# One layer: pooling and state-space mixer, then a gated feed-forward block

A Trainium2 kernel in Tile, and a series of changes to it. Each change is traced through the code, then its result is given.

The kernel carries 288 tokens (256 prompt, 32 sample) as feature-major tiles of 128 partitions through a mixer with pooling and state-space parts and then through a feed-forward block. The activations and weights that `mm3` multiplies are split into high and low F32R halves, and it accumulates three products of such halves in PSUM. Matmul accumulators share the five `acc` slots and the three `aux` slots, vector and scalar instructions evacuate them, and vector, scalar and pool instructions convolve, gate and square the results. Near the end the last two output feature tiles are finished in two runs, tokens 128 to 287 first and tokens 0 to 127 second, so that normalising and storing the first run overlaps the matmuls of the second. Recorded reads and writes of tiles order the work, and `tc.keep_in_program_order` fixes the order of selected instructions.

## The inputs

The reference program's inputs, by name, type and shape:

~~~text
x_prompt: float32 [1, 256, 2048]
x_sample: float32 [1, 32, 2048]
cache_pool: float32 [1, 1, 15, 1024]
state_ssd_conv: float32 [1, 1, 3, 2560]
state_ssd: float32 [1, 1, 32, 64, 128]
state_ffn_conv: float32 [1, 1, 2, 11264]
norm_mix_pre: float32 [1, 2048]
w_in: float32 [1, 2048, 5664]
w_pool: float32 [1, 4, 256, 256]
pool_scale: float32 [1, 1024]
ssd_conv_w: float32 [1, 4, 2560]
ssd_conv_b: float32 [1, 2560]
ssd_dt_bias: float32 [1, 32]
ssd_a_log: float32 [1, 32]
ssd_d: float32 [1, 32]
ssd_norm: float32 [1, 2048]
w_out: float32 [1, 3072, 2048]
norm_mix_post: float32 [1, 2048]
norm_ffn_pre: float32 [1, 2048]
w_up: float32 [1, 2048, 11264]
ffn_conv_w: float32 [1, 3, 11264]
ffn_conv_b: float32 [1, 11264]
w_down: float32 [1, 5632, 2048]
norm_ffn_post: float32 [1, 2048]
~~~

## The kernel

This version passes the check below. Parts that the changes do not touch are left out, as marked.

~~~python
from contextlib import ExitStack
import concourse.bass as bass
import concourse.tile as tile
from concourse import mybir
from concourse._compat import with_exitstack
from concourse.masks import make_identity
F32 = mybir.dt.float32
F32R = mybir.dt.float32r
AF = mybir.ActivationFunctionType
ALU = mybir.AluOpType
AX = mybir.AxisListType
PSUM = bass.MemoryType.PSUM
DRAM = bass.MemoryType.DRAM
P = 128
TC = {"schedule_with_timeline_sim": True}
D_MODEL = 2048
NP_ = 256
NS = 32
NT = NP_ + NS
D_POOL = 1024
D_SSD = 2048
CONV = 2560
HEADS = 32
D_FF = 5632
EPS = 1e-6
KD = D_MODEL // P
NX = D_SSD // P
NF = D_FF // P
NXC = CONV // P
NU = D_POOL // P
BLK = ((0, P), (P, P), (NP_, NS))
WINDOWS = (2, 4, 8, 16)
HALF = NF // 2
MW = 416
EVAC = 100
XS_RATE = (0, 0, 0, 1, 0, 1, 0, 1)
Z_RATE = (1, 0, 1, 0, 1, 1, 1, 0)
# ... lines 38 to 63 left out
):
    nc = tc.nc
    act, dve, pool, pe, sp = nc.scalar, nc.vector, nc.gpsimd, nc.tensor, nc.sync
    const = ctx.enter_context(tc.tile_pool(name="const", bufs=1))
    wpool = ctx.enter_context(tc.tile_pool(name="wpool", bufs=4))
    shift = ctx.enter_context(tc.tile_pool(name="shift", bufs=1))
    shift_t = shift.tile([P, 32], F32, name="shift_t")
    apool = ctx.enter_context(tc.tile_pool(name="apool", bufs=16))
    bpool = ctx.enter_context(tc.tile_pool(name="bpool", bufs=20))
    acc_ps = ctx.enter_context(tc.tile_pool(name="acc_ps", bufs=5, space=PSUM))
    aux_ps = ctx.enter_context(tc.tile_pool(name="aux_ps", bufs=3, space=PSUM))
    dram = ctx.enter_context(tc.tile_pool(name="dram", bufs=1, space=DRAM))
    def aux(shape, name):
        return aux_ps.tile(shape, F32, tag="aux", name=name)
    def atile(name):
        return apool.tile([P, 2, NT], F32R, tag="a", name=name)
    def btile(name):
        return bpool.tile([P, NT], F32, tag="b", name=name)
    def split_from(a, src, scale=None):
        if scale is None:
            act.activation(a[:, 0, :], src, AF.Copy)
            dve.tensor_tensor(a[:, 1, :], src, a[:, 0, :].bitcast(F32), op=ALU.subtract)
        else:
            return (
                act.activation(a[:, 0, :], src, AF.Copy, scale=scale),
                dve.scalar_tensor_tensor(
                    a[:, 1, :], src, scale, a[:, 0, :].bitcast(F32), op0=ALU.mult, op1=ALU.subtract
                ),
            )
    def wtile(part, n, nc_):
        t = wpool.tile([P, 1024 + 64], F32R, tag=part, name="w" + part)
        return t[:, 58 : 58 + n * nc_].rearrange("p (k c) -> p k c", k=n)
    ahead = [0]
    def fetch_w(view, kb, nk, c0, nc_):
        raw = wpool.tile([P, nk, nc_], F32, tag="raw", name="raw")
        with tc.high_priority(offset=ahead[0]):
            sp.dma_start(out=raw, in_=view[:, c0 // 256, kb : kb + nk, :nc_])
        return raw
# ... lines 102 to 116 left out
    def mm3(out, wh, wl, a, start, stop):
        pe.matmul(out, wh, a[:, 0, :], start=start, stop=False)
        pe.matmul(out, wh, a[:, 1, :], start=False, stop=False)
        pe.matmul(out, wl, a[:, 0, :], start=False, stop=stop)
    def project(view, groups, acts, ksplit, before=None, done=None, spare=0, hold=()):
        n_all = sum(-(-w // P) for _, w in groups)
        accs = [
            acc_ps.tile([P, NT], F32, tag="acc", name="acc") if m < n_all - spare else aux([P, NT], "acc_x")
# ... lines 125 to 146 left out
    def blocks_out(d, t, src, pool_):
        s = pool_.tile([P, NT], F32, tag="blocks", bufs=1, name="blocks")
        dve.transpose(s, src)
        dv = d[:, t * P : (t + 1) * P].rearrange("(j r) (i f) -> i r j f", r=32, f=32)
        for i in range(4):
            sp.dma_start(out=dv[i], in_=s[32 * i : 32 * (i + 1), :].rearrange("r (j f) -> r j f", f=32))
    K16 = [(0, 8), (8, 8)]
    ident = const.tile([P, P], F32, name="ident")
    make_identity(nc, ident)
    mean = const.tile([P, P], F32, name="mean")
    pool.memset(mean, 1.0 / D_MODEL)
    tri = const.tile([P, P], F32, name="tri")
# ... lines 159 to 162 left out
    eps_t = const.tile([P, 1], F32, name="eps_t")
    pool.memset(eps_t, EPS)
    pool.memset(shift_t, 0.0)
    warm = const.tile([P, 1], F32, name="warm")
    tc.keep_in_program_order(act.activation(warm, eps_t, AF.Copy))
    rec = const.tile([P, 16], F32, name="rec")
    for t in range(16):
        pool.memset(rec[:, t : t + 1], 1.0 / (t + 1))
    NE = 4
    ebuf = []
    for i in range(NE):
        e = const.tile([P, 326], F32, name=f"ebuf{i}")
        pool.memset(e, 0.0)
        ebuf.append(e)
    NB = 60 + 48
    N1 = NB + 100 + 24 + NX
    par1 = const.tile([P, N1], F32, name="par1")
    pc = const.tile([P, 120], F32, name="pc")
    pf = const.tile([P, 6, NF * 2], F32, name="pf")
    hp = const.tile([HEADS, 2], F32, name="hp")
    pah = const.tile([P, 100], F32, name="pah")
    g_ssd = const.tile([P, NX], F32, name="g_ssd")
    g_mix_pre = const.tile([P, KD], F32, name="g0")
    rstd = const.tile([P, NT], F32, tag="spread", bufs=3, name="rstd")
# ... lines 187 to 190 left out
    xin = start.enter_context(tc.tile_pool(name="xin", bufs=1))
    xT = xin.tile([P, KD, NT], F32, name="xT")
    wdt = xin.tile([P, KD, HEADS], F32, name="wdt")
    xsum = xin.tile([P, NT], F32, name="xsum")
    xn = []
    def input_tiles(kb, n):
        sp.dma_start(out=xT[:, kb : kb + n, :], in_=x_in[:, kb : kb + n, :])
    def input_squares(k):
        if k == 0:
            act.activation(xsum, xT[:, k, :], AF.Square)
        else:
            q = xin.tile([P, NT], F32, tag="xsq", bufs=2, name="xsq")
            act.activation(q, xT[:, k, :], AF.Square)
            pool.tensor_tensor(xsum, xsum, q, op=ALU.add)
    def root(o, p_, scale=1.0):
        act.activation(o, p_, AF.Sqrt, bias=eps_t[: p_.shape[0]], scale=scale)
        return dve.reciprocal(o, o)
    def input_rstd():
        p_ = aux([P, NT], "prs")
        pe.matmul(p_, mean, xsum, start=True, stop=True)
        root(rstd, p_)
    act.dma_start(out=g_mix_pre, in_=g0_in)
    input_tiles(0, 1)
    first = [acc_ps.tile([P, NT], F32, tag="acc", name="acc") if m < 5 else aux([P, NT], "acc_x") for m in range(6)]
    chunks = ((0, 1), (1, 1)) + tuple((k, 2) for k in range(2, KD, 2))
    x_with = {0: (1, 1), 1: (2, 2), 2: (4, 2), 4: (6, 3), 6: (9, 3), 8: (12, 4)}
    for kb, n in chunks:
        raw = wpool.tile([P, n, 768], F32, tag="raw", name="raw")
# ... lines 219 to 247 left out
    sel4 = const.tile([P, HEADS], F32, name="sel4")
# ... lines 249 to 255 left out
    v4 = const.tile([P, NT], F32, tag="spread", bufs=3, name="v4")
# ... lines 257 to 264 left out
    O_Z, O_X = D_POOL, D_POOL + D_SSD
    mixer = ExitStack()
    mp = mixer.enter_context(tc.tile_pool(name="mixer", bufs=1))
    scan_one = mp.tile([HEADS, NT], F32, name="scan_one")
# ... lines 269 to 272 left out
    sc_stage = const.tile([P, 2, 3, NXC], F32, name="sc_stage")
    np_stage = const.tile([P, 2, 15, NU], F32, name="np_stage")
# ... lines 275 to 279 left out
    more = [mp.tile([P, 326], F32, name=f"ebuf{NE + i}") for i in range(2)]
    for e in more:
        pool.memset(e, 0.0)
    def conv_in(i, p_):
        e = (ebuf + more)[n_conv[0] % (NE + 2)]
        n_conv[0] += 1
        with tc.high_priority(offset=EVAC):
            dve.tensor_tensor(e[:, 3:259], p_[:, :NP_], rstd[:, :NP_], op=ALU.mult)
            dve.tensor_tensor(e[:, 262:294], p_[:, NP_:], rstd[:, NP_:], op=ALU.mult)
        pool.tensor_copy(e[:, 259:262], hist_c[:, :, i])
        return e
    def conv_out(i, e, out):
# ... lines 292 to 294 left out
        c = mp.tile([P, 291], F32, tag="conv", bufs=2, name="conv")
# ... lines 296 to 300 left out
        th = mp.tile([P, 291], F32, tag="tanh", bufs=2, name="tanh")
# ... lines 302 to 304 left out
    v = mp.tile([HEADS, NT], F32, tag="z", bufs=4, name="v")
# ... lines 306 to 308 left out
    def htile(name, n=NT, tag=None):
        return mp.tile([HEADS, n], F32, tag=tag or name, name=name, bufs={"z": 4}.get(tag, 2) if tag else 1)
# ... lines 311 to 333 left out
    g = mp.tile([HEADS, 2, MW], F32, tag="m", bufs=2, name="g")[:, 0, :]
# ... lines 335 to 343 left out
    g_d = dram.tile([HEADS, MW], F32, name="g_d")
# ... lines 345 to 349 left out
    tok = mp.tile([P, 3, 2, HEADS], F32, name="tok")
    tokd = const.tile([P, 3, HEADS], F32, name="tokd")
# ... lines 352 to 365 left out
    b_d = dram.tile([NT, 2 * P], F32, name="b_d")
    cbt = mp.tile([P, 2, MW], F32, name="cbt")
# ... lines 368 to 379 left out
    elast = const.tile([P, HEADS + 32], F32, name="elast")
    def ssd_four(q):
        c = slice(2 * P * q, 2 * P * q + 2 * P)
        gb = mp.tile([P, 4, MW], F32, tag="gb", bufs=2, name="gb")
        sp.dma_start(out=gb, in_=g_d[4 * q : 4 * q + 4, :].unsqueeze(0).broadcast_to([P, 4, MW]))
        h0t = mp.tile([P, 2 * P], F32, tag="h0t", bufs=2, name="h0t")
        sp.dma_start(out=h0t, in_=state_ssd[:, c])
        xw = mp.tile([P, 3, 2 * P], F32, tag="xw", bufs=2, name="xw")
        sp.dma_start(out=xw[:, 0:2, :], in_=xs_d[:NP_, c].rearrange("(b p) c -> p b c", p=P))
        sp.dma_start(out=xw[:, 2, :], in_=xs_d[NT - P :, c])
        ce = mp.tile([P, 4, NS], F32, tag="ce", bufs=2, name="ce")
# ... lines 391 to 397 left out
        m = mp.tile([P, 4, MW], F32, tag="m", bufs=2, name="m")
# ... lines 399 to 408 left out
        for k in range(4):
            for j in range(4):
# ... lines 411 to 416 left out
                elif k == 2:
                    pe.matmul(y[:, 256:], xw[:, 2, c], m[:, j, 384:], start=True, stop=False)
                else:
                    pe.matmul(y[:, 256:], h0t[:, c], ce[:, j, :], start=False, stop=True)
        for i in range(2):
            t = 2 * q + i
            dve.scalar_tensor_tensor(xs[t], xs[t], dcol[:, t : t + 1], ys[i], op0=ALU.mult, op1=ALU.add)
    def gate_rstd(t):
        p_ = aux([P, NT], "psum_g")
        pe.matmul(p_, mean, gsum[t], start=True, stop=True)
        o = const.tile([P, NT], F32, tag="spread", bufs=3, name="rg")
        root(o, p_, 0.5)
        return o
    def sq_add(accum, src, pool_, first_):
        if first_:
            act.activation(accum, src, AF.Square)
        else:
            q = pool_.tile([P, NT], F32, tag="sq", bufs=2, name="sq")
            act.activation(q, src, AF.Square)
            pool.tensor_tensor(accum, accum, q, op=ALU.add)
    gsum = [mp.tile([P, NT], F32, tag="gsum", bufs=2, name="gsum") for _ in range(2)]
    zs = {}
    def gate_in(t, p_):
        z = mp.tile([P, NT], F32, tag="z", bufs=4, name="z")
        with tc.high_priority(offset=EVAC):
            dve.tensor_tensor(z, p_, rstd, op=ALU.mult)
        zs[t] = z
    def gate_silu(t):
        th = mp.tile([P, NT], F32, tag="tanh", bufs=2, name="tanh_z")
        act.activation(th, zs[t], AF.Tanh, scale=0.5)
        dve.scalar_tensor_tensor(zs[t], th, 1.0, zs[t], op0=ALU.add, op1=ALU.mult)
    def gate_mul(t):
        dve.tensor_tensor(xs[t], xs[t], zs[t], op=ALU.mult)
        sq_add(gsum[t // 8], xs[t], mp, t % 8 == 0)
    def xs_evac(i, ps):
        for j in range(2):
            xs_in[2 * i + j] = conv_in(2 * i + j, ps[j])
    def xs_conv(i):
        for j in range(2):
            o = btile("xs")
            conv_out(2 * i + j, xs_in[2 * i + j], o)
            blocks_out(xs_d, 2 * i + j, o, mp)
            xs.append(o)
    xs_d = dram.tile([NT, D_SSD], F32, name="xs_d")
    xs_evac(0, first[4:6])
# ... lines 462 to 465 left out
    def run_fours(n):
        for _ in range(n):
            if fours and 2 * fours[0] + 1 < len(xs):
                q = fours.pop(0)
                ssd_four(q)
                done[0] = 2 * q + 1
    def run_gates():
        while gates and gates[0] in zs and gates[0] <= done[0]:
            gate_mul(gates.pop(0))
    for i in range(1, NX // 2):
# ... lines 476 to 479 left out
    for i in range(NX // 2):
# ... lines 481 to 489 left out
        if i == 4:
            assert gates[0] >= 8
            rg.append(gate_rstd(0))
        if i > 4:
            for t in range(3 * i - 15, min(8, 3 * i - 12)):
                dve.tensor_tensor(xs[t], xs[t], rg[0], op=ALU.mult)
    run_fours(NX)
    run_gates()
    assert not gates and not fours
    ups = [project(win, [(768, 256)], xn, K16)]
    rg.append(gate_rstd(1))
    mixer.close()
    outp = ExitStack()
    op_ = outp.enter_context(tc.tile_pool(name="outp", bufs=1))
    mixp = {}
    for i in (6, 7, 4, 5, 2, 3, 0, 1):
        mixp[i] = op_.tile([P, 2, NT], F32R, name=f"mixp{i}")
    xT = op_.tile([P, KD, NT], F32, name="xT2")
    msum = op_.tile([P, NT], F32, name="msum")
    btok = op_.tile([P, 2, 3, P], F32, name="btok")
    msq = [op_.tile([P, NT], F32, name=f"msq{m}") for m in range(2)]
    xsum = op_.tile([P, NT], F32, name="xsum")
    poolp = ExitStack()
    up_ = poolp.enter_context(tc.tile_pool(name="poolp", bufs=1))
    ubuf = []
    for i in range(4):
        e = up_.tile([P, 350], F32, name=f"ubuf{i}")
        pool.memset(e, 0.0)
        ubuf.append(e)
    uin = {}
    mix = [None] * (NU + NX)
    n_u = [0]
    u_of = {}
    def pool_in(i, p_):
        u = u_of[i] = ubuf[n_u[0] % 4]
        n_u[0] += 1
        with tc.high_priority(offset=EVAC):
            dve.tensor_tensor(u[:, 15:271], p_[:, :NP_], rstd[:, :NP_], op=ALU.mult)
            dve.tensor_tensor(u[:, 286:318], p_[:, NP_:], rstd[:, NP_:], op=ALU.mult)
        pool.tensor_copy(u[:, 271:286], hist_u[:, :, i])
    def pool_tile(i):
# ... lines 531 to 536 left out
        while k < w:
            s = up_.tile([P, 318], F32, tag="win", bufs=3, name="win")
            dve.tensor_tensor(s[:, 2 * k - 1 :], cur[:, 2 * k - 1 : 318], cur[:, k - 1 : 318 - k], op=ALU.add)
            cur, k = s, 2 * k
        dve.scalar_tensor_tensor(
            cur[:, 15 : 14 + w], cur[:, 15 : 14 + w], float(w), rec[:, : w - 1], op0=ALU.mult, op1=ALU.mult
        )
        d = up_.tile([P, NT], F32, tag="dpool", bufs=2, name="dpool")
        dve.scalar_tensor_tensor(d[:, :NP_], cur[:, 15:271], 1.0 / w, u[:, 15:271], op0=ALU.mult, op1=ALU.subtract)
        dve.scalar_tensor_tensor(d[:, NP_:], cur[:, 286:318], 1.0 / w, u[:, 286:318], op0=ALU.mult, op1=ALU.subtract)
        a = up_.tile([P, 2, NT], F32R, tag="du", bufs=4, name="du")
        split_from(a, d)
        uin[i] = a
    def pool_group(i):
        raw = fetch_w(w_pool, 0, 2, 256 * i, 256)
        wq = split_w(raw, 0, 2, 256)[0]
        for j in range(2):
            o = acc_ps.tile([P, NT], F32, tag="acc", name="acc")
            c = slice(j * P, (j + 1) * P)
            for k, hi, lo in wq:
                mm3(o, hi[:, c], lo[:, c], uin[2 * i + k], k == 0, k == 1)
            a = mixp[2 * i + j]
            split_from(a, o, p_scale[:, 2 * i + j : 2 * i + j + 1])
            mix[2 * i + j] = a
    for n, i in enumerate((3, 2, 1, 0)):
        ps = ups.pop() if n == 0 else project(win, [(256 * i, 256)], xn, K16)
        for j in range(2):
            pool_in(2 * i + j, ps[j])
# ... lines 565 to 578 left out
    x1 = []
    p_m = aux([P, NT], "psum_m")
    last_sq = []
    def mix_out(p_):
        m = len(x1)
        o = btile("mg")
        if m < KD - 2:
            sq_add(msum, p_, op_, m == 0)
        else:
            q = msq[m - KD + 2]
            with tc.high_priority(offset=400):
                act.activation(q, p_, AF.Square)
            last_sq.append(q)
        if m == KD - 2:
            pe.matmul(p_m, mean, q, start=False, stop=False)
        act.activation(o, p_, AF.Copy, scale=g_mix_post[:, m : m + 1])
        x1.append(o)
    for gi in range(2):
        c = slice(gi * P, (gi + 1) * P)
        sp.dma_start(out=btok[:, gi, 0:2, :], in_=b_d[:NP_, c].rearrange("(b p) c -> p b c", p=P))
        sp.dma_start(out=btok[:, gi, 2, :], in_=b_d[NT - P :, c])
    stp = []
    def state_in(j):
        if not stp:
            poolp.close()
            stp.append(outp.enter_context(tc.tile_pool(name="stp", bufs=1)))
        x = stp[0].tile([P, 3, 512], F32, tag="sx", bufs=2, name="sx")
        h = stp[0].tile([P, 512], F32, tag="sh", bufs=2, name="sh")
        c = slice(512 * j, 512 * j + 512)
        pool.dma_start(out=x[:, 0:2, :], in_=xs_d[:NP_, c].rearrange("(b p) c -> p b c", p=P))
        pool.dma_start(out=x[:, 2, :], in_=xs_d[NT - P :, c])
        pool.dma_start(out=h, in_=state_ssd[:, c])
# ... lines 611 to 616 left out
    def state_p(j, x, h, pin=False):
        st = acc_ps.tile([P, 512], F32, tag="acc", name="pst")
        for b in range(2):
            ins = pe.matmul(st, btok[:, j // 2, b, :], x[:, b, :], start=b == 0, stop=b == 1)
            if pin:
                tc.keep_in_program_order(ins)
        ho = stp[0].tile([P, 512], F32, tag="ho", bufs=2, name="ho")
        act.activation(ho, st, AF.Copy)
        sp.dma_start(out=new_ssd_p[:, 512 * j : 512 * j + 512], in_=ho)
    def state_s(j, x, h, pin=False):
        st = acc_ps.tile([P, 512], F32, tag="acc", name="psts")
        ins = pe.matmul(st, btok[:, j // 2, 2, :], x[:, 2, :], start=True, stop=True)
        if pin:
            tc.keep_in_program_order(ins)
        ho = stp[0].tile([P, 512], F32, tag="ho", bufs=2, name="hos")
        act.activation(ho, st, AF.Copy)
        pool.tensor_tensor(ho, ho, h, op=ALU.add)
        sp.dma_start(out=new_ssd_s[:, 512 * j : 512 * j + 512], in_=ho)
    late_in = {}
    def mix_before(g):
        def hook(kb, n):
            if g == 0 and kb == 0:
                pool_group(0)
            if g == 7 and kb == 0:
                pe.matmul(p_m, mean, msum, start=True, stop=False)
        return hook
    for grp in ((0, 1), (2,), (3,), (4,), (5,), (6,), (7,)):
        project(
            wov, [(256 * c, 256) for c in grp], mix, [(8, 8), (16, 8), (0, 8)],
            mix_before(grp[0]), lambda m, p_: mix_out(p_),
        )
        if 2 <= grp[0] < 4:
# ... lines 649 to 653 left out
        if grp[0] == 0:
            sp.dma_start(out=xT, in_=x_in)
            act.dma_start(out=new_sconv, in_=sc_stage)
            act.dma_start(out=new_pool, in_=np_stage)
    state_s(3, *late_in[3], pin=True)
    tc.keep_in_program_order(pe.matmul(p_m, mean, last_sq[1], start=False, stop=True))
    state_p(3, *late_in[3], pin=True)
    state_s(2, *late_in[2], pin=True)
    state_p(2, *late_in[2], pin=True)
    rm = const.tile([P, NT], F32, tag="spread", bufs=3, name="rm")
    tc.keep_in_program_order(root(rm, p_m))
    hn = []
    up1 = [(aux([P, NT], "acc_x") if m in (3, 4) else acc_ps.tile([P, NT], F32, tag="acc", name="acc")) for m in range(7)]
    raws = {}
    def residual(t):
        tc.keep_in_program_order(dve.tensor_tensor(x1[t], x1[t], rm, op=ALU.mult))
        tc.keep_in_program_order(dve.tensor_tensor(x1[t], x1[t], xT[:, t, :], op=ALU.add))
    residual(0)
    for k in range(KD):
        if k % 2 == 0:
            raw = wpool.tile([P, 2, 896], F32, tag="raw", name="raw")
            with tc.high_priority(offset=ahead[0]):
                sp.dma_start(out=raw, in_=w_up1[:, k : k + 2, :])
        if k + 1 < KD:
            residual(k + 1)
        a = atile("hn")
        hi = act.activation(a[:, 0, :], x1[k], AF.Copy, scale=g_ffn_pre[:, k : k + 1])
        lo = dve.scalar_tensor_tensor(
            a[:, 1, :], x1[k], g_ffn_pre[:, k : k + 1], a[:, 0, :].bitcast(F32), op0=ALU.mult, op1=ALU.subtract
        )
        tc.keep_in_program_order(lo)
        if k == 0:
            act.activation(xsum, x1[k], AF.Square)
        else:
            q = op_.tile([P, NT], F32, tag="sq", bufs=2, name="sq")
            act.activation(q, x1[k], AF.Square)
            pool.tensor_tensor(xsum, xsum, q, op=ALU.add)
        hn.append(a)
        whi, wlo = wtile("hi", 1, 896)[:, 0, :], wtile("lo", 1, 896)[:, 0, :]
        with ExitStack() as order:
            order.enter_context(tc.high_priority(offset=ahead[0]))
            if k > 1:
                order.enter_context(tc.issue_after(hi.ins))
                order.enter_context(tc.issue_after(lo.ins))
            act.activation(whi, raw[:, k % 2, :], AF.Copy)
            dve.tensor_tensor(wlo, raw[:, k % 2, :], whi.bitcast(F32), op=ALU.subtract)
        for m in range(7):
            c = slice(m * P, (m + 1) * P)
            mm3(up1[m], whi[:, c], wlo[:, c], a, k == 0, k == KD - 1)
            if k == KD - 1 and m == 1:
                p_ = aux([P, NT], "psum_t")
                r2 = const.tile([P, NT], F32, tag="spread", bufs=3, name="r2")
                with tc.high_priority(offset=1000):
                    pe.matmul(p_, mean, xsum, start=True, stop=True)
                    root(r2, p_)
    x1d = dram.tile([NT, D_MODEL], F32, name="x1d")
    outp.close()
    ffn = ExitStack()
    fp = ffn.enter_context(tc.tile_pool(name="ffn", bufs=1))
    wuv, wdv = w_up, w_down
    fc_stage = fp.tile([P, 8 * NF + 48], F32, name="fc_stage")[:, : 8 * NF].rearrange("p (s r t) -> p s r t", s=2, r=2)
    nconv = [0]
    def fconv(i, p_):
        e = ebuf[nconv[0] % NE]
        nconv[0] += 1
        pool.tensor_copy(e[:, 258:260], pf[:, 4:6, i])
        with tc.high_priority(offset=EVAC):
            dve.tensor_tensor(e[:, 2:258], p_[:, :NP_], r2[:, :NP_], op=ALU.mult)
            dve.tensor_tensor(e[:, 260:292], p_[:, NP_:], r2[:, NP_:], op=ALU.mult)
        pool.tensor_copy(
            fc_stage[:, :, :, i], e[:, 256:324].rearrange("p (s c) -> p s c", c=34)[:, :, 0:2]
        )
        c = fp.tile([P, 290], F32, tag="fc", bufs=6, name="fc")
        act.activation(c, e[:, 0:290], AF.Identity, bias=pf[:, 3, i : i + 1], scale=pf[:, 0, i : i + 1])
        for r_ in range(1, 3):
            dve.scalar_tensor_tensor(c, e[:, r_ : r_ + 290], pf[:, r_, i : i + 1], c, op0=ALU.mult, op1=ALU.add)
        return c
    f = []
    def finish_pair(cg, cv):
        act.activation(cg, cg, AF.Silu)
        fr = fp.tile([P, NT], F32, tag="fr", bufs=2, name="fr")
        dve.tensor_tensor(fr[:, :NP_], cg[:, :NP_], cv[:, :NP_], op=ALU.mult)
        dve.tensor_tensor(fr[:, NP_:], cg[:, 258:], cv[:, 258:], op=ALU.mult)
        a = fp.tile([P, 2, NT], F32R, tag="fa", bufs=23, name="fa")
        split_from(a, fr)
        f.append(a)
    conv_ = {}
    def up(kind, j, view=None):
        def out(m, p_):
            conv_[kind, j + m] = fconv(kind * NF + j + m, p_)
        project(*((view, [(0, P)]) if view is not None else (wuv, [(kind * (D_FF - 512) + j * P - 512, 256)])), hn, K16, done=out)
    def up_half(lo_, hi_):
        for j in range(lo_, hi_, 2):
            if j == 0:
                for m, (kind, t) in enumerate(((0, 0), (0, 1), (1, 0), (1, 1))):
                    conv_[kind, t] = fconv(kind * NF + t, up1[m])
            elif j == 2:
                for m, (kind, t) in enumerate(((0, 2), (0, 3), (1, 2))):
                    conv_[kind, t] = fconv(kind * NF + t, up1[4 + m])
                up(1, 3, w_up2)
            else:
                up(0, j)
                up(1, j)
            for t in range(j - 6, j - 4) if 4 < j < KD + 6 else ():
                blocks_out(x1d, t, x1[t], fp)
            for q in range(j, j + 2):
                finish_pair(conv_.pop((0, q)), conv_.pop((1, q)))
    part = []
    up_half(0, HALF)
    for m in range(0, KD, 2):
        for p_ in project(wdv[:, :, 0:HALF, :], [(m * P, 256)], f[:HALF], [(0, 8), (8, 8), (16, 6)]):
            o = btile("part")
            act.activation(o, p_, AF.Copy)
            part.append(o)
    up_half(HALF, NF)
    sp.dma_start(out=new_fconv, in_=fc_stage)
    f2 = f[HALF:]
    fsum = fp.tile([P, NT], F32, tag="fc", bufs=6, name="fsum")
    tc.keep_in_program_order(act.activation(warm, eps_t, AF.Sqrt))
    xr = []
    for q in range(4):
        for b in range(2):
            t = apool.tile([P, 512], F32, tag="a", name="xr")
            sp.dma_start(out=t, in_=x1d[b * P : (b + 1) * P, 512 * q : 512 * (q + 1)])
            xr.append(t)
    xr_s = apool.tile([P, 512], F32, tag="a", name="xr_s")
    for q in range(4):
        sp.dma_start(out=xr_s[NS * q : NS * (q + 1), :], in_=x1d[NP_:NT, 512 * q : 512 * (q + 1)])
    ft = [apool.tile([P, 512], F32, tag="a", name="ft") for _ in range(6)]
    ft += [bpool.tile([P, NT], F32, tag="b", name="ft3") for _ in range(2)]
    ft_s = apool.tile([P, 512], F32, tag="a", name="ft_s")
    fd = dram.tile([NT, D_MODEL], F32, name="fd")
    K_RUN = 6
    A, B = slice(P, NT), slice(0, P)
    AB = (((1, P, P), (2, NP_, NS)), ((0, 0, P),))
    rf = const.tile([P, 3], F32, name="rf")
    p_f = [aux([P, 4], "psum_f")]
    last = {}
    def to_tokens(t):
        blocks_out(fd, t, part[t], fp)
        q, n = t // 4, (t % 4 + 1) * P
        if t % 4 == 3 or t == KD - 3:
            c = slice(512 * q, 512 * q + n)
            for b in range(2):
                sp.dma_start(out=ft[2 * q + b][:, :n], in_=fd[b * P : (b + 1) * P, c])
            sp.dma_start(out=ft_s[NS * q : NS * (q + 1), :n], in_=fd[NP_:NT, c])
    def turn(j, run):
        for b, o, n in AB[run]:
            c = slice(j * P, (j + 1) * P)
            t = part[KD - 2 + j][:, o : o + n]
            if b == 2:
                ins = pe.matmul(last[b][P - NS :, c], t, ident, start=True, stop=True)
            else:
                ins = pe.transpose(last[b][:, c], t, ident)
            if run == 0:
                tc.keep_in_program_order(ins)
    def feature_sums(sq, run, first_, last_):
        if run:
            pe.matmul(p_f[1][:, 0:1], sq[:, B], mean[:, 0:1], start=first_, stop=last_)
            return
        keep = (lambda ins: ins) if first_ else tc.keep_in_program_order
        keep(pe.matmul(p_f[0][:, 1:2], sq[:, P:NP_], mean[:, 0:1], start=first_, stop=False, skip_group_check=True))
        for q in range(4):
            keep(
                pe.matmul(
                    p_f[0][NS * q : NS * q + NS, 2:3], sq[:, NP_:], mean[:, 0:1],
                    start=False, stop=last_ and q == 3, skip_group_check=True,
                )
            )
    def final_rstd(run):
        c = slice(0, 1) if run else slice(1, 3)
        act.activation(rf[:, c], p_f[run][:, c], AF.Sqrt, bias=eps_t)
        dve.reciprocal(rf[:, c], rf[:, c])
    def down_out(t, p_):
        dve.tensor_tensor(part[t], part[t], p_, op=ALU.add)
        sq_add(fsum, part[t], fp, t == 0)
        act.activation(part[t], part[t], AF.Copy, scale=g_ffn_post[:, t : t + 1])
    def run_out(j, run, p_, sq):
        t = KD - 2 + j
        c = B if run else A
        for i in range(2):
            ins = dve.tensor_tensor(part[t][:, c], part[t][:, c], p_[:, i, :], op=ALU.add)
            if run and j:
                tc.keep_in_program_order(ins)
        act.activation(sq[:, c], part[t][:, c], AF.Square)
        act.activation(part[t][:, c], part[t][:, c], AF.Copy, scale=g_ffn_post[:, t : t + 1])
    def y_out(q, b):
        x = xr[2 * q + b]
        f_ = ft[2 * q + b]
        for o, n, src in (
            ((0, 512, f_),) if q < 3 else ((0, 2 * P, f_[:, : 2 * P]), (2 * P, 2 * P, last[b]))
        ):
            c = slice(o, o + n)
            ins = dve.scalar_tensor_tensor(x[:, c], src, rf[:, b : b + 1], x[:, c], op0=ALU.mult, op1=ALU.add)
            if b:
                tc.keep_in_program_order(ins)
        sp.dma_start(out=y_prompt[0][b * P : (b + 1) * P, 512 * q : 512 * (q + 1)], in_=x)
    n_tok = [0]
    def tokens_before(m):
        while n_tok[0] < m:
            to_tokens(n_tok[0])
            n_tok[0] += 1
    wd2 = wdv[:, :, HALF:, :]
    for m in range(0, KD - 2, 2):
        def hook(kb, n):
            if m and kb == 16:
                tokens_before(m)
        project(
            wd2, [(m * P, 256)], f2, [(0, 8), (8, 8), (16, 6)], hook, lambda j, p_: down_out(m + j, p_),
        )
    p1 = [acc_ps.tile([P, NT], F32, tag="acc", name="low") for _ in range(2)]
    pa = [acc_ps.tile([P, 2, NT - P], F32, tag="acc", name="run_a") for _ in range(2)]
    pb = [acc_ps.tile([P, 2, P], F32, tag="acc", name="run_b"), aux([P, 2, P], "run_b")]
    fsq = [fp.tile([P, NT], F32, tag="fr", bufs=2, name="fsq") for _ in range(2)]
    held = []
    for kb, n in ((0, K_RUN), (K_RUN, 8), (K_RUN + 8, 8)):
        raw = fetch_w(wd2, kb, n, (KD - 2) * P, 256)
        if kb == K_RUN:
            tokens_before(KD - 2)
            feature_sums(fsum, 0, True, False)
        for piece in split_w(raw, kb, n, 256):
            for low in (True, False) if kb else (True,):
                for j in range(2):
                    c = slice(j * P, (j + 1) * P)
                    for k, hi, lo in piece:
                        a = f2[k]
                        if kb == 0:
                            mm3(p1[j], hi[:, c], lo[:, c], a, k == 0, False)
                        elif low:
                            pe.matmul(p1[j], lo[:, c], a[:, 0, :], start=False, stop=k == HALF - 1)
                        else:
                            pe.matmul(pa[j], hi[:, c], a[:, :, A], start=k == K_RUN, stop=k == HALF - 1)
            if kb:
                held += piece
    for j in range(2):
        t = KD - 2 + j
        dve.tensor_tensor(part[t], part[t], p1[j], op=ALU.add)
    for j in range(2):
        run_out(j, 0, pa[j], fsq[j])
    last.update({1: acc_ps.tile([P, 2 * P], F32, tag="acc", name="pft"), 2: aux([P, 2 * P], "pft")})
    for j in range(2):
        c = slice(j * P, (j + 1) * P)
        for i, (k, hi, lo) in enumerate(held):
            tc.keep_in_program_order(
                pe.matmul(pb[j], hi[:, c], f2[k][:, :, B], start=k == K_RUN, stop=k == HALF - 1)
            )
            if j == 0 and i == 13:
                for i in range(2):
                    feature_sums(fsq[i], 0, False, i == 1)
                final_rstd(0)
            if j == 1 and i == 2:
                for i in range(2):
                    turn(i, 0)
                act.activation(ft_s[P - NS :, 2 * P :], last[2][P - NS :, :], AF.Copy)
        if j:
            for q in range(3):
                y_out(q, 1)
        run_out(j, 1, pb[j], fsq[j])
    p_f.append(acc_ps.tile([P, 4], F32, tag="acc", name="psum_f"))
    last[0] = acc_ps.tile([P, 2 * P], F32, tag="acc", name="pft")
    feature_sums(fsum, 1, True, False)
    for j in range(2):
        feature_sums(fsq[j], 1, False, j == 1)
    final_rstd(1)
    for j in range(2):
        turn(j, 1)
    y_out(3, 1)
    tc.keep_in_program_order(
        dve.scalar_tensor_tensor(xr_s, ft_s, rf[:, 2:3], xr_s, op0=ALU.mult, op1=ALU.add)
    )
    act.dma_start(out=y_sample[0].rearrange("s (q c) -> q s c", q=4), in_=xr_s)
    for q in range(4):
        y_out(q, 0)
    ffn.close()
_OUTS = [
    (1, 256, 2048), (1, 32, 2048), (P, 2, 15, NU), (P, 2, 3, NXC), (P, D_SSD), (P, D_SSD), (P, 2, 2, 2 * NF),
]
def _layout(np, i):
    def cols(a, n=1):
        a = np.asarray(a)
        return a.reshape(n, -1, P).transpose(2, 0, 1).reshape(P, -1)
    def weights(w):
        w = np.asarray(w)
        return w.reshape(w.shape[0] // P, P, w.shape[1] // 256, 256).transpose(1, 2, 0, 3)
# ... lines 938 to 942 left out
    return dict(
        x=x.T.reshape(KD, P, NT).transpose(1, 0, 2),
        g0=cols(i["norm_mix_pre"]),
        par1=np.concatenate([
# ... lines 947 to 954 left out
        w_first=np.concatenate(
            [w[:, o : o + 512], w[:, D_POOL + D_SSD : D_POOL + D_SSD + 256]], axis=1
        ).reshape(KD, P, 768).transpose(1, 0, 2),
        w_dt=w[:, o + 512 :].reshape(KD, P, HEADS).transpose(1, 0, 2),
        w_in=weights(w[:, :o]),
        w_pool=np.asarray(i["w_pool"])[0].reshape(4, 2, P, 256).transpose(2, 0, 1, 3),
        w_out=weights(np.asarray(i["w_out"])[0]),
        w_up1=np.concatenate([u[:, :256], u[:, D_FF : D_FF + 256], u[:, 256:512], u[:, D_FF + 256 : D_FF + 384]], axis=1)
        .reshape(KD, P, 896).transpose(1, 0, 2),
        w_up2=u[:, D_FF + 384 : D_FF + 512].reshape(KD, P, 1, P).transpose(1, 2, 0, 3),
        w_up=weights(np.concatenate([u[:, 512:D_FF], u[:, D_FF + 512 :]], axis=1)),
        w_down=weights(np.asarray(i["w_down"])[0]),
    )
def kernel(**inputs):
    import numpy as _np
    import concourse.bacc as _bacc
    from concourse.bass_utils import run_bass_kernel_spmd as _run
    nc = _bacc.Bacc("TRN2", target_bir_lowering=False, num_devices=1)
    arrays, args = {}, []
    for name, a in _layout(_np, inputs).items():
        a = _np.ascontiguousarray(a)
        arrays[f"in_{name}"] = a
        args.append(nc.dram_tensor(f"in_{name}", a.shape, mybir.dt.from_np(a.dtype), kind="ExternalInput").ap())
    for i, shape in enumerate(_OUTS):
        args.append(nc.dram_tensor(f"out_{i}", shape, F32, kind="ExternalOutput").ap())
    with tile.TileContext(nc, **TC) as tc:
        body(tc, *args)
    r = _run(nc, [arrays], core_ids=[0])
    y_p, y_s, n_pool, n_sconv, h_p, h_s, n_fconv = (_np.asarray(r.results[0][f"out_{i}"]) for i in range(len(_OUTS)))
    def rows(a, s):
        a = a[:, s]
        return _np.ascontiguousarray(a.transpose(1, 2, 0)).reshape(1, 1, a.shape[1], -1)
    def heads(a):
        return _np.ascontiguousarray(a.T).reshape(1, 1, HEADS, 64, P)
# ... lines 989 to 993 left out
~~~

## The check

Each version is built for the chip and then run in the instruction-level simulator with its race detector on. The run must end, and the outputs must be finite and agree with the reference within bounds. A version can fail by a data race (a PSUM bank conflict among them), a semaphore race, a deadlock, NaN or inf, wrong values, a read of memory that it has not written, or a refusal by the build. The simulator fills memory that was never written with NaN and refuses most reads of bytes that still belong to an earlier tile. Tile gives a tile its slot at its first write; tiles of one tag take their slots in the order in which the code first writes them, while other ready work may be reordered; a deadlock over slots is found when the kernel is built.

## Change 1, to the kernel above

~~~diff
--- before.py
+++ after.py
@@ -811,14 +811,11 @@
         if run:
             pe.matmul(p_f[1][:, 0:1], sq[:, B], mean[:, 0:1], start=first_, stop=last_)
             return
-        keep = (lambda ins: ins) if first_ else tc.keep_in_program_order
-        keep(pe.matmul(p_f[0][:, 1:2], sq[:, P:NP_], mean[:, 0:1], start=first_, stop=False, skip_group_check=True))
+        pe.matmul(p_f[0][:, 1:2], sq[:, P:NP_], mean[:, 0:1], start=first_, stop=False, skip_group_check=True)
         for q in range(4):
-            keep(
-                pe.matmul(
-                    p_f[0][NS * q : NS * q + NS, 2:3], sq[:, NP_:], mean[:, 0:1],
-                    start=False, stop=last_ and q == 3, skip_group_check=True,
-                )
+            pe.matmul(
+                p_f[0][NS * q : NS * q + NS, 2:3], sq[:, NP_:], mean[:, 0:1],
+                start=False, stop=last_ and q == 3, skip_group_check=True,
             )
     def final_rstd(run):
         c = slice(0, 1) if run else slice(1, 3)
~~~

The change drops `tc.keep_in_program_order` from the run-0 matmuls of `feature_sums`, leaving their order to the scheduler while the `pb` matmuls around them stay pinned. Two things are to be checked: whether every `start=False` matmul into `p_f[0]` runs after the `start=True` one that clears its bank, and whether `final_rstd(0)` reads `p_f[0][:, 1:3]` only after the sums of both `fsq` tiles are in.

`feature_sums(fsum, 0, True, False)` stands at `kb == K_RUN`, ahead of the loops over `held`. It issues five matmuls into `p_f[0]`: one with `start=first_` true on column 1, and four with `start=False` on column 2, one per 32-partition quadrant. The two calls on `fsq` add ten more, all `start=False`. All 15 outputs lie in one tile of 16 bytes per partition, hence in one bank, and accesses to one bank of a tile keep the order of the code. The clearing matmul is first. The Trainium skill's PSUM page states that it clears the bits of the whole bank on the written quadrants, so column 2 is overwritten by the first call and added to by the other two.

`final_rstd(0)` reads `p_f[0][:, 1:3]` and is written after both `fsq` calls, so its read waits for all 15 matmuls. The sums need `fsq`, filled by `run_out(j, 0, pa[j], fsq[j])` from `pa`; they need no `pb`, so the pinned `pb` chain forms no circle with them.

Verdict: it passes the check.

Result: the version passed the check.

## Change 2, on top of change 1

~~~diff
--- before.py
+++ after.py
@@ -802,11 +802,9 @@
             c = slice(j * P, (j + 1) * P)
             t = part[KD - 2 + j][:, o : o + n]
             if b == 2:
-                ins = pe.matmul(last[b][P - NS :, c], t, ident, start=True, stop=True)
+                pe.matmul(last[b][P - NS :, c], t, ident, start=True, stop=True)
             else:
-                ins = pe.transpose(last[b][:, c], t, ident)
-            if run == 0:
-                tc.keep_in_program_order(ins)
+                pe.transpose(last[b][:, c], t, ident)
     def feature_sums(sq, run, first_, last_):
         if run:
             pe.matmul(p_f[1][:, 0:1], sq[:, B], mean[:, 0:1], start=first_, stop=last_)
@@ -890,19 +888,17 @@
     last.update({1: acc_ps.tile([P, 2 * P], F32, tag="acc", name="pft"), 2: aux([P, 2 * P], "pft")})
     for j in range(2):
         c = slice(j * P, (j + 1) * P)
-        for i, (k, hi, lo) in enumerate(held):
-            tc.keep_in_program_order(
-                pe.matmul(pb[j], hi[:, c], f2[k][:, :, B], start=k == K_RUN, stop=k == HALF - 1)
-            )
-            if j == 0 and i == 13:
-                for i in range(2):
-                    feature_sums(fsq[i], 0, False, i == 1)
-                final_rstd(0)
-            if j == 1 and i == 2:
+        for k, hi, lo in held:
+            pe.matmul(pb[j], hi[:, c], f2[k][:, :, B], start=k == K_RUN, stop=k == HALF - 1)
+            if j == 1 and k == K_RUN + 7:
                 for i in range(2):
                     turn(i, 0)
                 act.activation(ft_s[P - NS :, 2 * P :], last[2][P - NS :, :], AF.Copy)
-        if j:
+        if j == 0:
+            for i in range(2):
+                feature_sums(fsq[i], 0, False, i == 1)
+            final_rstd(0)
+        else:
             for q in range(3):
                 y_out(q, 1)
         run_out(j, 1, pb[j], fsq[j])
@@ -915,9 +911,7 @@
     for j in range(2):
         turn(j, 1)
     y_out(3, 1)
-    tc.keep_in_program_order(
-        dve.scalar_tensor_tensor(xr_s, ft_s, rf[:, 2:3], xr_s, op0=ALU.mult, op1=ALU.add)
-    )
+    dve.scalar_tensor_tensor(xr_s, ft_s, rf[:, 2:3], xr_s, op0=ALU.mult, op1=ALU.add)
     act.dma_start(out=y_sample[0].rearrange("s (q c) -> q s c", q=4), in_=xr_s)
     for q in range(4):
         y_out(q, 0)
~~~

The change unpins the `turn` and `pb` matmuls and the `xr_s` update, moves the run-0 `fsq` sums and `final_rstd(0)` behind all `pb[0]` matmuls, and runs `turn(i, 0)` at `k == K_RUN + 7`. Two things are to be checked: whether `last[1]` and `last[2]` can get slots while `pb` and `p_f[0]` are live, and whether `rf[:, 1:3]` is complete before `y_out(q, 1)` and the `xr_s` update read it.

`acc` has five slots. In order of first write they go to `p1[0]`, `p1[1]`, `pa[0]`, `pa[1]` and `pb[0]`; `last[1]` is the sixth. The first four are last read by the adds of `p1[j]` and by `run_out(j, 0, pa[j], fsq[j])`, none of which needs `pb`, so their slots come back and `last[1]` gets one. `aux` has three slots, and `p_f[0]`, `pb[1]` and `last[2]` are first written in that order, so they fit side by side. The earlier holders `psum_t`, `up1[3]` and `up1[4]` are read out by `root` and `fconv` well before.

`held` covers `k` from 6 to 21, so `k == K_RUN + 7` is met once for `j == 1`. The branch `j == 0` issues both `fsq` sums and then `final_rstd(0)`, whose `AF.Sqrt` and `dve.reciprocal` write `rf[:, 1:3]`. The code writes `y_out(q, 1)` in the pass `j == 1`, and the `xr_s` update after the loop. They read columns 1 and 2, and these read-after-write dependencies order them without any pin.

Verdict: it passes the check.

Result: the version passed the check.

## Change 3, to the kernel above

~~~diff
--- before.py
+++ after.py
@@ -811,10 +811,9 @@
         if run:
             pe.matmul(p_f[1][:, 0:1], sq[:, B], mean[:, 0:1], start=first_, stop=last_)
             return
-        keep = (lambda ins: ins) if first_ else tc.keep_in_program_order
-        keep(pe.matmul(p_f[0][:, 1:2], sq[:, P:NP_], mean[:, 0:1], start=first_, stop=False, skip_group_check=True))
+        all_ = [pe.matmul(p_f[0][:, 1:2], sq[:, P:NP_], mean[:, 0:1], start=first_, stop=False, skip_group_check=True)]
         for q in range(4):
-            keep(
+            all_.append(
                 pe.matmul(
                     p_f[0][NS * q : NS * q + NS, 2:3], sq[:, NP_:], mean[:, 0:1],
                     start=False, stop=last_ and q == 3, skip_group_check=True,
~~~

The change appends the run-0 matmuls of `feature_sums` to a list `all_` that nothing reads, and no longer passes them to `tc.keep_in_program_order`. Two things are to be checked: whether `final_rstd(0)` reads `p_f[0][:, 1:3]` only after the last accumulation into it, and whether the `start=True` matmul into `p_f[0]` precedes all `start=False` ones without the pins.

`final_rstd(0)` is called at `j == 0 and i == 13`, directly after `feature_sums(fsq[i], 0, False, i == 1)` has been called for both tiles. Each call issues one matmul into `p_f[0][:, 1:2]` and four into `p_f[0][:, 2:3]`, so ten accumulations precede the `AF.Sqrt` activation that reads `p_f[0][:, 1:3]`. The activation reads exactly the columns they write. That read-after-write dependency comes from the accesses themselves, so the activation waits for the tenth with or without a pin.

The `start=True` matmul belongs to `feature_sums(fsum, 0, True, False)` at `kb == K_RUN`; it was never pinned, since `keep` returned its argument when `first_` held. It is the first access to `p_f[0]`, and the 14 `start=False` matmuls write the same bank of the same tile, so each depends on what the code wrote there before it. All 15 run on one engine, and the Trainium skill's TensorE page states that matmuls start and complete in program order. The bank is therefore cleared once, before any accumulation, and the unused list `all_` changes no dependency.

Verdict: it passes the check.

Result: the version passed the check.

## Change 4, to the kernel above

~~~diff
--- before.py
+++ after.py
@@ -893,15 +893,9 @@
     last.update({1: acc_ps.tile([P, 2 * P], F32, tag="acc", name="pft"), 2: aux([P, 2 * P], "pft")})
     for j in range(2):
         c = slice(j * P, (j + 1) * P)
-        for i, (k, hi, lo) in enumerate(held):
-            tc.keep_in_program_order(
-                pe.matmul(pb[j], hi[:, c], f2[k][:, :, B], start=k == K_RUN, stop=k == HALF - 1)
-            )
-            if j == 0 and i == 13:
-                for i in range(2):
-                    feature_sums(fsq[i], 0, False, i == 1)
-                final_rstd(0)
-            if j == 1 and i == 2:
+        for k, hi, lo in held:
+            pe.matmul(pb[j], hi[:, c], f2[k][:, :, B], start=k == K_RUN, stop=k == HALF - 1)
+            if j == 1 and k == K_RUN + 7:
                 for i in range(2):
                     turn(i, 0)
                 act.activation(ft_s[P - NS :, 2 * P :], last[2][P - NS :, :], AF.Copy)
~~~

The change unpins the `pb` matmuls, takes the run-0 `feature_sums` calls on `fsq` and `final_rstd(0)` out of their loop, and runs the pinned `turn(i, 0)` at `k == K_RUN + 7`. Two things are to be checked: whether `last[1]` and `last[2]` can get slots at that point, and whether `rf[:, 1:3]` is written from the full sums in `p_f[0]` before `y_out(q, 1)` and the `xr_s` update read it.

`last[1]` is the sixth `acc` tile after `p1[0]`, `p1[1]`, `pa[0]`, `pa[1]` and `pb[0]`. The adds of `p1[j]` and `run_out(j, 0, pa[j], fsq[j])` read the first four without needing `pb`, so of five slots four come back. `last[2]` is the third `aux` tile after `p_f[0]` and `pb[1]`, and there are three slots. Both get a slot at `k == K_RUN + 7`.

`rf` is a tile of three columns, and only `final_rstd` writes it. `final_rstd(0)` writes `rf[:, 1:3]` and `final_rstd(1)` writes `rf[:, 0:1]`. The diff deletes the only call with argument 0 and puts it nowhere else; the two `fsq` sums into `p_f[0]` go with it. Columns 1 and 2 of `rf` thus have no writer.

At `j == 1`, `y_out(0, 1)` issues a `dve.scalar_tensor_tensor` with the scalar `rf[:, b : b + 1]` for `b = 1`, which reads column 1 never written. The `xr_s` update would read the equally empty column 2, but the pins on the vector engine put it later. These outputs would be scaled by values that no instruction computed.

Verdict: it reads memory that it has not written, or goes out of bounds.

Result: the version read memory that it had not written, or went out of bounds.

~~~text
RuntimeError: Attempt to read data for sbuf tensor rf_13633 (id: 1554) accessed memory that's uninitialized
~~~
